# A change to a kernel

A Trainium2 kernel in raw Bass. Each change is traced through the code before it is run; then its result is given, and at the end why.

## The inputs

From the reference program:

~~~python
D_MODEL = 1024
BATCH = 1
SEQ = 256
DEPTH = 2
N_HEADS = 16
HEAD_DIM = D_MODEL // N_HEADS
ATTN_W = N_HEADS * HEAD_DIM
DIL_PAIRS = ((128, 1), (512, 4), (2048, 16))
N_DIL = len(DIL_PAIRS)
BLOCK = 128
KV_RANK = 256
N_IDX_HEADS = 8
IDX_DIM = 64
TOPK_MAX = 256
N_MEM = 256
N_CROSS_HEADS = 4
CROSS_HEAD_DIM = 64
CROSS_WIDTH = N_CROSS_HEADS * CROSS_HEAD_DIM
REL_BUCKETS = 32
REL_MAX_DIST = 2048
D_FF_DENSE = 2816
N_EXPERTS = 8
TOP_K_EXPERTS = 2
D_FF_EXPERT = 3584
RMS_EPS = 1e-6
NEG_INF = -1e30
A_IN = N_DIL * ATTN_W + 2 * ATTN_W + CROSS_WIDTH
B_IN = ATTN_W + KV_RANK + N_IDX_HEADS * IDX_DIM + IDX_DIM + N_IDX_HEADS + CROSS_WIDTH
OUT_IN = ATTN_W + CROSS_WIDTH
N_EVEN = (DEPTH + 1) // 2
N_ODD = DEPTH // 2
kernel_name = "hybrid_dilated_dsa_moe_decoder"
_drawn_inputs = setup_inputs
def setup_inputs(seed: int = 0) -> dict:
    key = jax.random.key(seed)
    ks = iter(jax.random.split(key, 32))
    nrm = lambda shape, fan_in: jax.random.normal(next(ks), shape, jnp.float32) * (fan_in ** -0.5)
    gain = lambda shape: 1.0 + 0.02 * jax.random.normal(next(ks), shape, jnp.float32)
    D = D_MODEL
    return {
        "x": jax.random.normal(next(ks), (BATCH, SEQ, D), jnp.float32),
        "mem": jax.random.normal(next(ks), (BATCH, N_MEM, D), jnp.float32),
        "rel_bias": 0.2 * jax.random.normal(next(ks), (REL_BUCKETS, N_HEADS), jnp.float32),
        "mem_norm": gain((D,)),
        "final_norm": gain((D,)),
        "mixer_norm": gain((DEPTH, D)),
        "ffn_norm": gain((DEPTH, D)),
        "w_mem_kv": nrm((DEPTH, D, 2 * CROSS_WIDTH), D),
        "w_out": nrm((DEPTH, OUT_IN, D), OUT_IN),
        "even_w_in": nrm((N_EVEN, D, A_IN), D),
        "even_w_gate": nrm((N_EVEN, D, D_FF_DENSE), D),
        "even_w_up": nrm((N_EVEN, D, D_FF_DENSE), D),
        "even_w_down": nrm((N_EVEN, D_FF_DENSE, D), D_FF_DENSE),
        "odd_w_in": nrm((N_ODD, D, B_IN), D),
        "odd_kv_norm": gain((N_ODD, KV_RANK)),
        "odd_w_uk": nrm((N_ODD, KV_RANK, N_HEADS, HEAD_DIM), KV_RANK),
        "odd_w_uv": nrm((N_ODD, KV_RANK, N_HEADS, HEAD_DIM), KV_RANK),
        "odd_w_router": nrm((N_ODD, D, N_EXPERTS), D),
        "odd_w_gate": nrm((N_ODD, N_EXPERTS, D, D_FF_EXPERT), D),
        "odd_w_up": nrm((N_ODD, N_EXPERTS, D, D_FF_EXPERT), D),
        "odd_w_down": nrm((N_ODD, N_EXPERTS, D_FF_EXPERT, D), D_FF_EXPERT),
    }
def setup_inputs(seed=0):
    import zlib
    import numpy as np
    out = dict(_drawn_inputs(seed))
    spreads = {}
    factors = {'mem_norm': 4.842, 'final_norm': 2.879, 'odd_kv_norm': 3.261}
    for name, (base, spread) in spreads.items():
        noise = np.random.default_rng([zlib.crc32(name.encode()), seed]).standard_normal(out[name].shape)
        drawn = base * np.exp(spread * noise) if base else spread * noise
        out[name] = __import__('jax').numpy.asarray(drawn.astype(out[name].dtype))
    for name, factor in factors.items():
        out[name] = (out[name] * factor).astype(out[name].dtype)
    return out
~~~

## The kernel

This version passes the check below. Parts that the changes do not touch are left out, as marked.

~~~python
import math
from contextlib import ExitStack
import numpy as np
import concourse.bass as bass
from concourse import mybir
F32 = mybir.dt.float32
F32R = mybir.dt.float32r
I32 = mybir.dt.int32
U32 = mybir.dt.uint32
ALU = mybir.AluOpType
ACT = mybir.ActivationFunctionType
AX_X = mybir.AxisListType.X
P = 128
D = 1024
DC = D // P
SEQ = 256
TT = SEQ // P
HEADS, HD = 16, 64
PAIRS = HEADS // 2
# ... lines 20 to 22 left out
EPS = 1e-6
# ... lines 24 to 28 left out
RANK = 256
RC = RANK // P
IDX_HEADS = 8
TOPK = min(256, SEQ // 4)
FF = 2816
FC = FF // P
EXPERTS = 8
FE = 3584
FT = 512
NT = FE // FT
CAP = 128
EXTRA = 2 * SEQ // (CAP + 1)
NPASS = EXPERTS + EXTRA
COLS = NPASS + 1
RING = 7
UNIT = 1024
HALF = 2 * UNIT
# ... lines 46 to 51 stand in the diff
G_MEM, G_MIX0, G_FFN0, G_MIX1, G_FFN1, G_KV, G_N = 0, 8, 16, 24, 32, 40, 42
def distance_buckets(n):
    half = BUCKETS // 2
# ... lines 55 to 58 left out
def shape_constants():
    c = np.zeros((P, C_N), np.float32)
    row, col = np.arange(P)[:, None], np.arange(P)[None, :]
    c[:, C_ID:C_ID + P] = row == col
# ... lines 63 to 73 left out
ORDER = [("gate", 0), ("up", 0)]
# ... lines 75 to 79 left out
FFN = [("gate", 0), ("up", 0)]
# ... lines 81 to 85 left out
class Units:
    def __init__(self):
        self.slot, self.previous, self.loads, self.at = [], [], [], {}
        last, loaded = [None] * SLOTS, [0] * SLOTS
        def add(key, slot, loads=1):
# ... lines 91 to 113 left out
U = Units()
# ... lines 115 to 130 left out
        self.kind = "cross" if self.cross else ("even", "odd")[l]
        self.mats = 1 if self.cross else self.nbr + 2
# ... lines 133 to 144 left out
def pair_at(l, g):
    return Pair(l, g // 2, g % 2)
def steps(l, engine, one):
    last = PAIRS // 2 - 3
    span = range(0, last + 1)
    with engine.Fori(0, last + 1) as i:
        for par in range(2):
            now = Pair(l, i, par, span)
            nxt = Pair(l, i + (par + 1) // 2, (par + 1) % 2, [k + (par + 1) // 2 for k in span])
            aft = Pair(l, i + 1, par, [k + 1 for k in span])
            one(now, nxt, aft)
    for g in range(2 * (last + 1), NPAIR):
        one(pair_at(l, g), *(pair_at(l, h) if h < NPAIR else None for h in (g + 1, g + 2)))
# ... lines 158 to 164 stand in the diff
    w_kv = (rows(w_mem_kv[0]), rows(w_mem_kv[1]))
    w_o = (rows(w_out[0]), rows(w_out[1]))
# ... lines 167 to 176 left out
    Q_X = (NBR + 2) * D
# ... lines 178 to 180 left out
    O_X = O_WI + IDX_HEADS
    with ExitStack() as ctx:
        def sb(name, shape, dt=F32):
            return ctx.enter_context(nc.sbuf_tensor(name, shape, dt))
        def sem(name):
            return ctx.enter_context(nc.semaphore(name))
        ps = ctx.enter_context(nc.psum_tensor("ps", [P, 8, 512], F32))
# ... lines 188 to 190 left out
        bias = big[:, 9216:13312].rearrange("p (h s) -> p h s", h=HEADS)
# ... lines 192 to 194 left out
        X = sb("X", [P, TT, D])
        XH = sb("XH", [P, TT, D])
# ... lines 197 to 201 left out
        gn = sb("gn", [P, G_N])
# ... lines 203 to 205 left out
        tmp = sb("tmp", [P, CAUSAL])
# ... lines 207 to 214 left out
        small = sb("small", [P, 64])
        qiT = sb("qiT", [P, 4, SEQ])
        kiT = sb("kiT", [P, SEQ])
        c_hi = sb("c_hi", [P, RC, SEQ], F32R)
        c_lo = sb("c_lo", [P, RC, SEQ], F32R)
        selm = sb("selm", [P, CAUSAL])
        rt = selm
        itab = sb("itab", [P, 4], I32)
        uidx = sb("uidx", [P, TT, 8], U32)
        nar = vT[0:8, :]
        ebuf = qT[0:HEADS, :, :, :].rearrange("h r b n -> h (r b n)")[:, 0:384]
# ... lines 226 to 228 left out
        iota = con[:, C_IOTA:C_IOTA + P]
        iota8 = con[:, C_IOTA:C_IOTA + 8]
        causal = con[:, C_MASK + 768:C_MASK + 1024]
        ss, ms, sd, rstd = (small[:, i:i + 2] for i in (0, 2, 4, 6))
# ... lines 233 to 235 left out
        cN = pn[:, :].rearrange("p (t r) -> p t r", t=TT)
        rl = z[:, 0:2 * CAUSAL].rearrange("p (r s) -> p r s", r=2)
# ... lines 238 to 248 left out
        Sg = pn[:, 0:256].rearrange("p (t s) -> p t s", t=TT)
        SG = pn[:, 256:512].rearrange("p (t s) -> p t s", t=TT)
        SGT = kiT[:, :]
        lg, sel, gate_e, oh0, oh1 = (rt[:, i:i + 16].rearrange("p (t k) -> p t k", t=2)
                                     for i in (0, 16, 32, 48, 64))
        top8 = rt[:, 80:96].rearrange("p (t k) -> p t k", t=2)
        idxf = rt[:, 96:112].rearrange("p (t k) -> p t k", t=2)
        slot1 = rt[:, 112:128].rearrange("p (t k) -> p t k", t=2)
        slotc = rt[:, 128:152].rearrange("p (t k) -> p t k", t=2)
        gatec = rt[:, 152:176].rearrange("p (t k) -> p t k", t=2)
# ... lines 259 to 265 stand in the diff
        s_ss, s_ms, s_sd, s_rstd, s_xh, s_ntr, s_nhi, s_nlo = map(
            sem, ("sum_squares", "mean_square", "root", "rstd", "normalised", "norm_turned", "norm_hi", "norm_lo"))
        s_xr = sem("residual_added")
        s_raw = [sem(f"raw_in{s}") for s in range(SLOTS)]
        s_hi, s_lo, s_used = map(sem, ("unit_hi", "unit_lo", "unit_used"))
        names = ("evacuated", "turned_v", "values", "scores", "scores_read", "masked", "max", "exp",
                 "added", "summed", "probs", "probs_turned", "probsT", "mixed", "mix_hi", "mix_lo", "dve_rden")
        s_at = [{n: sem(f"{n}{l}") for n in names} for l in range(2)]
        s_mp, s_me, s_mvt, s_mv = map(sem, ("mem_projected", "mem_evacuated", "mem_turned", "mem_values"))
        s_fs, s_fh, s_fhi, s_fa = map(sem, ("ffn_silu", "ffn_hidden", "ffn_hidden_hi", "ffn_hidden_lo"))
        s_wi, s_qie, s_wie = map(sem, ("idx_weights_turned", "idx_qk_sb", "idx_weights_sb"))
# ... lines 277 to 284 stand in the diff
        s_silu, s_h, s_ht, s_ehi, s_elo, s_y, s_cmb, s_xadd = map(
            sem, ("silu_done", "hidden", "hidden_turned", "hidden_hi", "hidden_lo", "y_out", "combined", "x_added"))
        s_fin, s_out, s_fgin = map(sem, ("final", "stored", "final_gain_in"))
        NORM_MEM, NORM_MIX0, NORM_FFN0, NORM_MIX1, NORM_FFN1, NORM_END = range(6)
        GCOL = (G_MEM, G_MIX0, G_FFN0, G_MIX1, G_FFN1)
        XR = {NORM_MIX0: 0, NORM_FFN0: 2, NORM_MIX1: 4, NORM_FFN1: 6}
# ... lines 291 to 320 left out
        def _(sp):
            def load(i, first, units, src, n=UNIT):
# ... lines 323 to 326 left out
                dst = raw[slot][:, 0:n].rearrange("p (c n) -> p c n", c=src.shape[1])
                sp.dma_start(dst, src).then_inc(s_raw[slot], 16)
            def mat(pair, m):
                l, g = pair.l, pair.g
                if pair.cross:
                    col = (Q_X, O_X)[l] + (g - PAIRS) * P
# ... lines 333 to 353 left out
            sp.dma_start(gn[:, :], gains).then_inc(s_con, 16)
# ... lines 355 to 359 left out
            def ffn_load(i, first, ns):
                kind, c0 = FFN[ns[0]]
                c = along(i, first, [FFN[n][1] for n in ns])
                src = ffn_w[kind][:, bass.ds(c, 1), :] if kind == "down" else ffn_w[kind][:, :, bass.ds(c * P, P)]
# ... lines 364 to 374 left out
            for half in range(2):
                dst = raw[U.slot[u]].rearrange("p (c n) -> p c n", c=DC)[:, :, half * HD:(half + 1) * HD]
                sp.dma_start(dst, w_in[1][:, :, O_KI:O_KI + HD]).then_inc(s_raw[U.slot[u]], 16)
# ... lines 378 to 383 left out
            def half_load(i, e):
                (kind, j), h = ORDER[i // 2], i % 2
                if kind == "down":
                    src = expert_w[kind][:, bass.ds(e * (FE // P) + 4 * j + 2 * h, 2), :]
                else:
                    src = expert_w[kind][:, bass.ds(e * DC + 4 * h, 4), j * FT:(j + 1) * FT]
                s = ring_slot(i)
                dst = ring[s].rearrange("p (c n) -> p c n", c=src.shape[1])
                sp.dma_start(dst, src).then_inc(s_ring[s], 16)
# ... lines 393 to 404 left out
            sp.wait_ge(s_isc, IDX_HEADS)
            sp.dma_start(fin_gain, bass.AP(final_norm.tensor, 0, [[0, P], [1, D]])).then_inc(s_fgin, 16)
# ... lines 407 to 410 left out
            sp.wait_ge(s_tab, 1)
            n_pass = sp.value_load(itab[0:1, 0:1], min_val=EXPERTS, max_val=NPASS)
            for k in range(EXTRA):
                e = sp.value_load(itab[0:1, 1 + k:2 + k], min_val=0, max_val=EXPERTS - 1)
                with sp.If(n_pass > EXPERTS + k):
                    for i in range(2 * TILES):
                        half_free(i, PASS_UNITS * (EXPERTS + k) + BASE)
                        half_load(i, e)
            sp.wait_ge(s_fin, TT)
            sp.dma_start(out_d, XH[:, :, :]).then_inc(s_out, 16)
            sp.wait_ge(s_out, 16)
# ... lines 422 to 433 stand in the diff
                    pool.wait_ge(s_at[0]["scores_read"], 2 * g - 1)
                for b in range(NBR):
                    m = con[:, C_MASK + b * 256:C_MASK + (b + 1) * 256].rearrange("p (o s) -> p o s", o=1)
                    nc.gpsimd.tensor_tensor(bmp[:, par, :, b, :], bias[:, bass.ds(2 * g, 2), :],
                                            m.broadcast_to([P, 2, 256]), ALU.add).then_inc(s_bm, 1)
# ... lines 439 to 444 left out
        def _(pe):
# ... lines 446 to 457 left out
            HS, MS, CS = (h_hi, h_lo), (m_hi, m_lo), (c_hi, c_lo)
            def tok(t):
                return slice(t * P, (t + 1) * P)
            def norm_turn(k):
                for c in range(DC):
                    if DC * k + c >= 4:
                        pe.wait_ge(s_nlo, DC * k + c - 3)
                    for t in range(TT):
                        if c == 0:
                            pe.wait_ge(s_xh, TT * k + t + 1)
                        last = tr(norm_bank(c)[:, tok(t)], XH[:, t, c * P:(c + 1) * P], ident)
                    last.then_inc(s_ntr, 1)
            def product(dst, w, src, kc, norm=None):
                for c in range(kc):
                    if norm is not None:
                        pe.wait_ge(s_nlo, DC * norm + c + 1)
                    last = mm3(dst, part(w, A_, c, A_), part(src, A_, c, A_), c == 0, c == kc - 1)
                last.then_inc(s_used, 1)
            def project(pair, m, norm=None):
                S = s_at[pair.l]
                n = pair.before() + m
# ... lines 479 to 484 stand in the diff
                S = s_at[pair.l]
                pe.wait_ge(S["evacuated"], pair.before() + pair.mats)
# ... lines 487 to 491 left out
            def scores(pair, hh):
# ... lines 493 to 496 left out
                elif not (isinstance(pair.g, int) and pair.g == 0):
# ... lines 498 to 528 left out
            def out_unit(l, ch):
                if ch == 0:
                    pe.wait_ge(s_at[l]["evacuated"], pair_at(l, NPAIR - 1).before() + 1)
# ... lines 532 to 585 left out
            mm(ps[0:HEADS, 2, 0:384], relb[:, :], con[0:BUCKETS, C_HOT:C_HOT + 384], start=True, stop=True).then_inc(s_e, 1)
            norm_turn(NORM_MEM)
            for n in range(8):
# ... lines 589 to 592 left out
                if n % 4 >= 2:
                    pe.wait_ge(s_me, n + 1)
                    v = 2 * (n // 4) + n % 2
                    if v:
                        pe.wait_ge(s_mv, v)
# ... lines 598 to 604 stand in the diff
            stream(0, NORM_MIX0)
            norm_turn(NORM_FFN0)
            def ffn_unit(i, first, ns, start=False, stop=False, norm=None):
                kind, c0 = FFN[ns[0]]
                c = along(i, first, [FFN[n][1] for n in ns])
                w = split(i, first, [U.at[("ffn", n)] for n in ns], 1 if kind == "down" else DC)
                par = c0 % 2
                if kind == "down":
# ... lines 613 to 635 left out
            def narrow(u, sb_count):
                product(ps[0:8, 7, 0:SEQ], split(0, 0, [u], DC, NARROW), HS, DC, NORM_FFN1 if sb_count == 2 else None)
                yield
                pe.wait_ge(s_nar, sb_count)
# ... lines 640 to 643 left out
            next(turning)
            for j in range(4):
# ... lines 646 to 660 stand in the diff
                mm(ps[:, h % 2, 0:P], qiT[r, h // 2, 0:P], kiT[r, 0:P], start=True, stop=True)
                mm(ps[:, h % 2, P:CAUSAL], qiT[r, h // 2, P:SEQ], kiT[r, :], start=True, stop=True).then_inc(s_isc, 1)
            pe.wait_ge(s_cch, 4)
            for c in range(RC):
# ... lines 665 to 671 stand in the diff
            norm_turn(NORM_FFN1)
            turning = narrow(U.at[("router", 0)], 2)
            next(turning)
            next(turning).then_inc(s_lg, 1)
            pe.wait_ge(s_sl, 1)
            mm(ps[:, 6, 0:8], tri, sel[:, 0, :], start=True, stop=True)
            mm(ps[:, 6, 8:16], ones, sel[:, 0, :], start=True, stop=False)
# ... lines 679 to 686 stand in the diff
                    for t in range(TT):
                        last = mm(ps[:, 5 + c // 4, (c % 4) * P:(c % 4 + 1) * P], XH[:, t, c * P:(c + 1) * P], Sg[:, t, :],
# ... lines 689 to 698 left out
            def expert_unit(u, p):
# ... lines 700 to 704 left out
                if kind == "down":
                    if q == 0:
                        pe.wait_ge(s_elo, NT * p + j + 2)
                    for hf in range(2):
                        last = mm3(ps[:, 2 + hf, :], part((e_hi, e_lo), A_, q, A_),
                                   part(w, A_, 0, slice(hf * 512, (hf + 1) * 512)), j == 0 and q == 0, j == NT - 1 and q == 3)
                else:
                    if q == 0:
                        pe.wait_ge(s_silu if kind == "gate" else s_h, NT * p + j + 1)
                    for k in range(2):
                        last = mm3(ps[:, 0 if kind == "gate" else 1, :], part((g_hi, g_lo), A_, 2 * q + k, A_),
                                   part(w, A_, k, A_), q == 0 and k == 0, q == 3 and k == 1)
                last.then_inc(s_used, 1)
            def turn_hidden(j, p):
                pe.wait_ge(s_h, NT * p + j + 2)
                pe.wait_ge(s_elo, NT * p + j + 1)
# ... lines 721 to 727 stand in the diff
                    kind, j = ORDER[u // 4]
                    if u % 4 == 0:
                        if kind == "up" and j:
                            turn_hidden(j - 1, p)
                        if kind == "gate" and j == 1:
                            combine(p)
                        if kind == "down" and j == 0:
                            pe.wait_ge(s_xadd, TT * p + 3)
                        if kind == "down" and j == NT - 1:
# ... lines 737 to 745 left out
        def _(act):
            A = nc.scalar.activation
# ... lines 748 to 757 left out
            def norm_stats(k):
                src = XH if k == NORM_MEM else X
# ... lines 760 to 764 left out
                elif k == NORM_END:
                    act.wait_ge(s_xadd, TT * n_pass_[0] + 3)
# ... lines 767 to 772 left out
                A(sd, ms, ACT.Sqrt).then_inc(s_sd, 1)
            def norm_hi(k):
                act.wait_ge(s_con, 32)
                dst = m_hi if k == NORM_MEM else h_hi
                for c in range(DC):
                    act.wait_ge(s_ntr, DC * k + c + 1)
                    A(dst[:, c, :], norm_bank(c), ACT.Copy,
                      scale=gn[:, GCOL[k] + c:GCOL[k] + c + 1]).then_inc(s_nhi, 1)
            def evac(pair, m):
# ... lines 782 to 789 left out
                dst = qT[:, pair.par, m, :] if m < pair.nbr else kT[:, pair.par, :] if m == pair.nbr else vT[:, :]
                nc.scalar.copy(dst, ps[:, pair.bank(m), 0:SEQ]).then_inc(S["evacuated"], 1)
# ... lines 792 to 804 left out
            def step(now, nxt, aft):
# ... lines 806 to 841 left out
                nc.scalar.copy(m_hi[:, bass.ds(now.g, 1), :].rearrange("p o n -> p (o n)"), ps[:, 6, 0:SEQ]).then_inc(S["mix_hi"], 1)
# ... lines 843 to 854 left out
            nc.scalar.copy(ebuf, ps[0:HEADS, 2, 0:384]).then_inc(s_eb, 1)
# ... lines 856 to 858 left out
            norm_stats(NORM_MIX0)
            for n in range(8):
# ... lines 861 to 864 left out
                else:
                    if q:
                        act.wait_ge(s_mvt, q)
                    nc.scalar.copy(vT[:, :], ps[:, 3 + n % 2, 0:SEQ]).then_inc(s_me, 1)
                    act.wait_ge(s_mvt, q + 1)
# ... lines 870 to 876 stand in the diff
            for n in range(4, SLOTS):
                hi(0, 0, [U.at[("ffn", n)]])
            norm_hi(NORM_FFN0)
            def silu(i, first, ns):
# ... lines 881 to 887 left out
                A(fsg[:, c0 % 2, :], ps[:, 4 + c0 % 2, 0:SEQ], ACT.Silu).then_inc(s_fs, 1)
# ... lines 889 to 905 left out
            norm_hi(NORM_MIX1)
            for n in range(SLOTS, 8):
                hi(0, 0, [U.at[("idx", n)]])
            def narrow_out(u, count):
                act.wait_ge(s_used, u + 1)
                nc.scalar.copy(nar, ps[0:8, 7, 0:SEQ]).then_inc(s_nar, 1)
            narrow_out(U.at[("idx", IDX_W)], 1)
            nc.scalar.copy(kiT[:, :], ps[:, 2, 0:SEQ])
# ... lines 914 to 930 stand in the diff
            stream(1)
            hi(0, 0, [U.at[("router", 0)]], NARROW)
            norm_stats(NORM_FFN1)
            norm_hi(NORM_FFN1)
            narrow_out(U.at[("router", 0)], 2)
            def expert_hi(u, p, before=None):
                i, slot = u // 2, u % SLOTS
                s = ring_slot(i)
                act.wait_ge(s_ring[s], 16 * (2 * TILES // RING * p + i // RING + 1))
                act.wait_ge(s_used, PASS_UNITS * p + BASE + u - SLOTS + 1)
# ... lines 941 to 949 stand in the diff
                for c in range(DC):
                    last = A(g_hi[:, c, :], ps[:, 5 + c // 4, (c % 4) * P:(c % 4 + 1) * P], ACT.Copy,
                             scale=gn[:, G_FFN1 + c:G_FFN1 + c + 1])
# ... lines 953 to 955 left out
                nc.scalar.copy(e_hi.rearrange("p k n -> p (k n)"), ps[:, 4, :]).then_inc(s_ehi, 1)
            def y_out(need):
# ... lines 958 to 963 stand in the diff
                    if u == 5:
                        y_out(PASS_UNITS * p + BASE)
                    if v >= 0 and v % 4 == 3:
                        kind, j = ORDER[v // 4]
                        if kind == "gate":
# ... lines 969 to 972 left out
                            A(esg, ps[:, 0, :], ACT.Silu).then_inc(s_silu, 1)
# ... lines 974 to 981 left out
        def _(dve):
# ... lines 983 to 989 left out
            def lo_mat(pair, m):
                if pair is not None and m < pair.mats:
                    lo(pair.idx, pair.span[0], pair.unit(m), width(pair, m))
            def rest_scaled(dst, src, gain, lead):
                return V.scalar_tensor_tensor(out=dst, in0=src, scalar=gain, in1=lead.bitcast(F32),
                                              op0=ALU.mult, op1=ALU.subtract)
            def norm_rows(k):
                src = XH if k == NORM_MEM else X
                dve.wait_ge(s_ss, k + 1)
                V.tensor_scalar(ms, ss, 1.0 / D, EPS, ALU.mult, ALU.add).then_inc(s_ms, 1)
                dve.wait_ge(s_sd, k + 1)
                V.reciprocal(rstd, sd).then_inc(s_rstd, 1)
# ... lines 1002 to 1004 left out
                for t in range(TT):
                    V.tensor_scalar(XH[:, t, :], src[:, t, :], rstd[:, t:t + 1], None, ALU.mult).then_inc(s_xh, 1)
# ... lines 1007 to 1012 left out
            def head_scores(pair, hh):
# ... lines 1014 to 1020 left out
                for t, (a, b) in enumerate(tiles):
                    src = score_banks(pair, hh, t)
# ... lines 1023 to 1026 left out
                    add = bmp[:, pair.par, hh, :, cols] if pair.l == 0 else bias[:, bass.ds(n, 1), cols]
# ... lines 1028 to 1031 left out
                if pair.kind == "odd":
                    V.tensor_tensor(zv[:, 0, :], zv[:, 0, :], selm[:, :], ALU.add).then_inc(S["masked"], 1)
# ... lines 1034 to 1037 left out
            def head_probs(pair, hh):
# ... lines 1039 to 1042 left out
                V.reciprocal(rden[:, hh, :], den[:, hh, :]).then_inc(S["dve_rden"], 1)
                src = pv[:, 0, :]
                if pair.nbr == NBR:
                    V.tensor_tensor(tmp[:, :], pv[:, 0, :], pv[:, 1, :], ALU.add).then_inc(S["added"], 1)
                    dve.wait_ge(S["added"], n + 1)
                    V.tensor_tensor(tmp[:, :], tmp[:, :], pv[:, 2, :], ALU.add).then_inc(S["summed"], 1)
                    dve.wait_ge(S["summed"], n + 1)
                    src = tmp[:, :]
# ... lines 1051 to 1055 left out
            def step(now, nxt, aft):
# ... lines 1057 to 1065 left out
                else:
# ... lines 1067 to 1072 left out
                    lo_mat(aft, 1)
                    lo_mat(aft, 2)
                    outs(lo, now, 2)
                if nxt is not None:
                    head_scores(nxt, 0)
                dve.wait_ge(S["mix_hi"], now.g + 1)
                rest(m_lo[:, bass.ds(now.g, 1), :].rearrange("p o n -> p (o n)"), ps[:, 6, 0:SEQ],
                     m_hi[:, bass.ds(now.g, 1), :].rearrange("p o n -> p (o n)")).then_inc(S["mix_lo"], 1)
                outs(lo, now, 3)
# ... lines 1082 to 1092 stand in the diff
                dve.wait_ge(s_used, need)
                for t in range(TT):
                    Xt = X[:, t, :].rearrange("p (k n) -> p k n", k=2)
                    V.tensor_tensor(Xt, Xt, banks(t), ALU.add).then_inc(s_xr, 1)
# ... lines 1097 to 1100 left out
            norm_rows(NORM_MIX0)
            for n in range(SLOTS, 8):
                lo(0, 0, [U.at[("mem", n)]])
            norm_lo(NORM_MIX0)
# ... lines 1105 to 1110 left out
            def hidden(i, first, ns):
# ... lines 1112 to 1118 left out
                V.tensor_tensor(fh[:, par, :], fsg[:, par, :], ps[:, 6 + par, 0:SEQ], ALU.mult).then_inc(s_fh, 1)
# ... lines 1120 to 1142 left out
            for n in range(SLOTS, 8):
                lo(0, 0, [U.at[("idx", n)]])
# ... lines 1145 to 1158 stand in the diff
                if h:
                    dve.wait_ge(s_acc, h)
                for t, (a, b) in enumerate(tiles):
                    w = wis[:, t, h:h + 1]
                    if h == 0:
                        last = V.tensor_scalar(scr[:, 0, a:b], rl[:, 0, a:b], w, None, ALU.mult)
                    else:
# ... lines 1166 to 1175 stand in the diff
                dve.wait_ge(s_acc, IDX_HEADS)
# ... lines 1177 to 1183 stand in the diff
                    last.then_inc(s_tk, 1)
                    dve.wait_ge(s_tk, n + 1)
# ... lines 1186 to 1190 left out
                V.tensor_scalar(scr[:, 1 - cur, :], scr[:, cur, :], -1e35, NEG, ALU.is_gt, ALU.mult).then_inc(s_tk, 1)
                dve.wait_ge(s_tk, n + 1)
                V.tensor_tensor(selm[:, 0:P], scr[:, 1 - cur, 0:P], causal[:, P:SEQ], ALU.add)
                V.tensor_tensor(selm[:, P:CAUSAL], scr[:, 1 - cur, P:CAUSAL], causal, ALU.add).then_inc(s_sel, 1)
# ... lines 1195 to 1201 left out
            def link(ins):
                chain[0] += 1
                ins.then_inc(s_rch, 1)
                dve.wait_ge(s_rch, chain[0])
            dve.wait_ge(s_lg, 1)
            V.tensor_copy(lg, ps[:, 7, 256:272].rearrange("p (t k) -> p t k", t=TT)).then_inc(s_tk, 1)
            n = TOPK_STEPS + 2
            dve.wait_ge(s_tk, n)
            for t in range(TT):
# ... lines 1211 to 1217 stand in the diff
            link(V.tensor_copy(idxf, uidx[:, :, :]))
            for t in range(TT):
                V.tensor_scalar(oh0[:, t, :], iota8, idxf[:, t, 0:1], None, ALU.is_equal)
# ... lines 1221 to 1264 stand in the diff
            V.memset(SGT, 0.0).then_inc(s_sgte, 1)
            dve.sem_inc(s_h, 1)
            dve.sem_inc(s_elo, 1)
            dve.sem_inc(s_xadd, 1)
            def expert_lo(u, p):
# ... lines 1270 to 1279 stand in the diff
                    last = rest_scaled(g_lo[:, c, :], ps[:, 5 + c // 4, (c % 4) * P:(c % 4 + 1) * P],
                                       gn[:, G_FFN1 + c:G_FFN1 + c + 1], g_hi[:, c, :])
# ... lines 1282 to 1285 left out
            def add_rows(p):
                for t in range(TT):
                    dve.wait_ge(s_cmb, TT * p + t + 1)
# ... lines 1289 to 1295 stand in the diff
            with dve.Fori(0, n_pass) as p:
                for u in range(PASS_UNITS):
                    v = u - SLOTS
                    if v >= 0 and v % 4 == 3:
                        kind, j = ORDER[v // 4]
                        if kind == "gate" and j:
                            hidden_lo(j - 1, p)
                        if kind == "up":
                            dve.wait_ge(s_silu, NT * p + j + 2)
                            dve.wait_ge(s_used, PASS_UNITS * p + BASE + v + 1)
                            V.tensor_tensor(eh, esg, ps[:, 1, :], ALU.mult).then_inc(s_h, 1)
                            if j == 0:
                                dve.wait_ge(s_S, p + 1)
# ... lines 1309 to 1323 left out
            for t in range(TT):
                V.tensor_tensor(XH[:, t, :], XH[:, t, :], fin_gain, ALU.mult).then_inc(s_fin, 1)
# ... lines 1326 to 1328 left out
def kernel(**inputs):
# ... lines 1330 to 1338 left out
    for name in _INS:
        arrays[f"in_{name}"] = given[name]
        args.append(nc.dram_tensor(f"in_{name}", given[name].shape, mybir.dt.from_np(given[name].dtype),
                                   kind="ExternalInput").ap())
# ... lines 1343 to 1346 left out
~~~

## The check

Each version is built for the chip and then run in the instruction-level simulator with its race detector on. The run must end, and the outputs must be finite and agree with the reference within bounds. A version can fail by a data race, a semaphore race, a deadlock, NaN or inf, wrong values, a read of memory that it has not written, or a refusal by the build. The simulator fills memory that was never written with NaN and refuses most reads of bytes that still belong to an earlier tile.

## Change 1, to the kernel above

~~~diff
--- before.py
+++ after.py
@@ -46,6 +46,7 @@
 SLOTS = 6
 OUT_IN_STEP = 5
 NARROW = DC * EXPERTS
+COPIES = 32
 CAUSAL = P + SEQ
 C_ID, C_MASK, C_TRI, C_ONES, C_IOTA, C_HOT = 0, 128, 1152, 1280, 1408, 1536
 C_N = C_HOT + 384
@@ -158,7 +159,7 @@
 def build(nc, x, mem, rel_bias, gains, final_norm, consts, w_mem_kv, w_out, even_w_in, even_w_gate,
           even_w_up, even_w_down, odd_w_in, odd_w_uk, odd_w_uv, odd_w_router, odd_w_gate, odd_w_up,
           odd_w_down, out):
-    scratch = nc.dram_tensor("bias_rows", [P, HEADS, 384], F32, kind="Internal").ap()
+    scratch = nc.dram_tensor("bias_rows", [COPIES, HEADS, 384], F32, kind="Internal").ap()
     def rows(w):
         return w.rearrange("(c p) n -> p c n", p=P)
     w_in = (rows(even_w_in[0]), rows(odd_w_in[0]))
@@ -259,7 +260,6 @@
         dlt, ex2, den2, g1, g2 = (rt[:, i:i + 2] for i in (176, 178, 180, 182, 184))
         over, pa, pb, pc = (rt[:, i:i + 8] for i in (192, 200, 208, 216))
         ind = rt[:, 224:248].rearrange("p (k e) -> p k e", k=EXTRA)
-        junk8 = rt[:, 248:256]
         tabf = rt[:, 256:260]
         s_x, s_con, s_mem, s_rel = map(sem, ("x_in", "consts_in", "mem_in", "rel_in"))
         s_e, s_eb, s_scrw, s_bias, s_bm = map(sem, ("rel_rows", "rel_rows_sb", "rows_out", "bias_in", "bias_masked"))
@@ -277,8 +277,8 @@
         s_cch, s_ctr, s_chi, s_clo, s_isc, s_rl, s_acc, s_sel, s_tk = map(
             sem, ("latent_chain", "latent_turned", "latent_hi", "latent_lo", "idx_scores", "idx_relu", "idx_added",
                   "keys_chosen", "topk_chain"))
-        s_nar, s_lg, s_ex2, s_rch, s_sl, s_rank, s_tab = map(
-            sem, ("narrow_sb", "logits", "gate_exp", "route_chain", "chosen", "ranked", "passes_known"))
+        s_cnt, s_nar, s_lg, s_ex2, s_rch, s_sl, s_rank, s_tab = map(
+            sem, ("counts_read", "narrow_sb", "logits", "gate_exp", "route_chain", "chosen", "ranked", "passes_known"))
         s_ring = [sem(f"ring_in{s}") for s in range(RING)]
         s_S, s_SG, s_gat, s_ghi, s_glo, s_sgt, s_sgte = map(
             sem, ("pick_ready", "put_ready", "gathered", "tokens_hi", "tokens_lo", "put_turned", "putT"))
@@ -422,12 +422,13 @@
         @block.gpsimd
         def _(pool):
             pool.wait_ge(s_eb, 1)
-            src = ebuf.rearrange("h (o j) -> h o j", o=1).broadcast_to([HEADS, P, 384])
+            src = ebuf.rearrange("h (o j) -> h o j", o=1).broadcast_to([HEADS, COPIES, 384])
             pool.dma_start(scratch.rearrange("p h j -> h p j"), src).then_inc(s_scrw, 16)
             pool.wait_ge(s_scrw, 16)
-            skew = bass.AP(scratch.tensor, P - 1, [[HEADS * 384 - 1, P], [384, HEADS], [1, 256]])
-            pool.dma_start(bias, skew).then_inc(s_bias, 16)
-            pool.wait_ge(s_bias, 16)
+            for p0 in range(0, P, COPIES):
+                skew = bass.AP(scratch.tensor, P - 1 - p0, [[HEADS * 384 - 1, COPIES], [384, HEADS], [1, 256]])
+                pool.dma_start(bias[p0:p0 + COPIES, :, :], skew).then_inc(s_bias, 16)
+            pool.wait_ge(s_bias, 16 * (P // COPIES))
             pool.wait_ge(s_con, 32)
             def mask_pair(g, par, first):
                 if not first:
@@ -479,6 +480,8 @@
                 if not (isinstance(n, int) and n < 2):
                     pe.wait_ge(S["evacuated"], n - 1)
                 src, kc = (CS, RC) if pair.kind == "odd" and m > 0 else (HS, DC)
+                if src is CS:
+                    pe.wait_ge(s_clo, RC)
                 w = split(pair.idx, pair.span[0], pair.unit(m), kc, width(pair, m))
                 product(ps[:, pair.bank(m), 0:SEQ], w, src, kc, norm)
             def turn_values(pair):
@@ -598,7 +601,8 @@
                     for t in range(TT):
                         last = tr(ps[:, 7, tok(t)], vT[:, tok(t)], ident)
                     last.then_inc(s_mvt, 1)
-            norm_turn(NORM_MIX0)
+                if n == 3:
+                    norm_turn(NORM_MIX0)
             pe.wait_ge(s_me, 8)
             pe.wait_ge(s_mv, 4)
             pe.wait_ge(s_eb, 1)
@@ -646,15 +650,18 @@
                 w = split(0, 0, [U.at[("idx", IDX_Q + j)]], DC)
                 product(ps[:, 3 + j // 2, (j % 2) * SEQ:(j % 2 + 1) * SEQ], w, HS, DC)
             next(turning).then_inc(s_wi, 1)
-            for n in range(2):
+            def latent(n):
                 w = split(0, 0, [U.at[("idx", IDX_C + n)]], 4)
                 for t in range(TT):
                     for c in range(4):
                         last = mm3(ps[:, 5 + t, 0:RANK], part(HS, A_, 4 * n + c, tok(t)), part(w, A_, c, A_),
                                    n == 0 and c == 0, n == 1 and c == 3, skip_group_check=True)
                 last.then_inc(s_used, 1)
-            pe.wait_ge(s_qie, 2)
+            latent(0)
             for h in range(IDX_HEADS):
+                if h == 2:
+                    latent(1)
+                pe.wait_ge(s_qie, 1 + h // 4)
                 if h >= 2:
                     pe.wait_ge(s_rl, h - 1)
                 r = slice(HD * (h % 2), HD * (h % 2) + HD)
@@ -665,7 +672,6 @@
                 for t in range(TT):
                     last = tr(ps[:, 2, c * SEQ + t * P:c * SEQ + (t + 1) * P], cN[:, t, c * P:(c + 1) * P], ident)
             last.then_inc(s_ctr, 1)
-            pe.wait_ge(s_clo, RC)
             pe.wait_ge(s_rl, IDX_HEADS)
             pe.wait_ge(s_wie, 1)
             stream(1)
@@ -679,8 +685,6 @@
             mm(ps[:, 6, 8:16], tri, sel[:, 1, :], start=False, stop=True)
             mm(ps[:, 6, 16:24], ones, sel[:, 0, :], start=True, stop=False)
             mm(ps[:, 6, 16:24], ones, sel[:, 1, :], start=False, stop=True).then_inc(s_rank, 1)
-            pe.wait_ge(s_tab, 1)
-            n_pass = pe.value_load(itab[0:1, 0:1], min_val=EXPERTS, max_val=NPASS)
             def gather(p):
                 pe.wait_ge(s_S, p + 1)
                 for c in range(DC):
@@ -721,7 +725,10 @@
                 for k in range(4):
                     last = tr(ps[:, 4, tok(k)], eh[:, tok(k)], ident)
                 last.then_inc(s_ht, 1)
+            pe.wait_ge(s_cnt, 1)
             gather(0)
+            pe.wait_ge(s_tab, 1)
+            n_pass = pe.value_load(itab[0:1, 0:1], min_val=EXPERTS, max_val=NPASS)
             with pe.Fori(0, n_pass) as p:
                 pe.wait_ge(s_glo, p + 1)
                 for u in range(PASS_UNITS):
@@ -870,7 +877,8 @@
                     nc.scalar.copy(vx[:, q, :, :].rearrange("p t n -> p (t n)"), ps[:, 7, 0:SEQ]).then_inc(s_mv, 1)
                 if n + SLOTS < 8:
                     hi(0, 0, [U.at[("mem", n + SLOTS)]])
-            norm_hi(NORM_MIX0)
+                if n == 3:
+                    norm_hi(NORM_MIX0)
             act.wait_ge(s_scrw, 16)
             stream(0)
             norm_stats(NORM_FFN0)
@@ -914,17 +922,17 @@
             for j in range(2):
                 act.wait_ge(s_used, U.at[("idx", IDX_Q + 2 * j + 1)] + 1)
                 nc.scalar.copy(qiT[:, 2 * j:2 * j + 2, :].rearrange("p a n -> p (a n)"), ps[:, 3 + j, :]).then_inc(s_qie, 1)
+            for h in range(IDX_HEADS):
+                act.wait_ge(s_isc, h + 1)
+                if h >= 2:
+                    act.wait_ge(s_acc, h - 1)
+                A(rl[:, h % 2, :], ps[:, h % 2, 0:CAUSAL], ACT.Relu, scale=HD ** -0.5).then_inc(s_rl, 1)
             act.wait_ge(s_used, U.at[("idx", IDX_C + 1)] + 1)
             for t in range(TT):
                 last = A((tmp, pts)[t][:, 0:RANK], ps[:, 5 + t, 0:RANK], ACT.Square, accum_out=ss[:, t:t + 1])
             last.then_inc(s_cch, 1)
             act.wait_ge(s_cch, 2)
             A(sd, ms, ACT.Sqrt).then_inc(s_cch, 1)
-            for h in range(IDX_HEADS):
-                act.wait_ge(s_isc, h + 1)
-                if h >= 2:
-                    act.wait_ge(s_acc, h - 1)
-                A(rl[:, h % 2, :], ps[:, h % 2, 0:CAUSAL], ACT.Relu, scale=HD ** -0.5).then_inc(s_rl, 1)
             act.wait_ge(s_ctr, 1)
             for c in range(RC):
                 A(c_hi[:, c, :], ps[:, 2, c * SEQ:(c + 1) * SEQ], ACT.Copy, scale=gn[:, G_KV + c:G_KV + c + 1]).then_inc(s_chi, 1)
@@ -941,9 +949,6 @@
                 nc.scalar.copy(w_hi[:, slot, :], ring[s][:, (u % 2) * UNIT:(u % 2 + 1) * UNIT]).then_inc(s_hi, 1)
             act.wait_ge(s_rch, 1)
             A(ex2, dlt, ACT.Exp).then_inc(s_ex2, 1)
-            act.wait_ge(s_tab, 1)
-            n_pass = act.value_load(itab[0:1, 0:1], min_val=EXPERTS, max_val=NPASS)
-            n_pass_ = [n_pass]
             act.sem_inc(s_silu, 1)
             def gathered(p):
                 act.wait_ge(s_gat, p + 1)
@@ -958,6 +963,9 @@
                 act.wait_ge(s_used, need)
                 nc.scalar.copy(ysb, ps[:, 2:4, :].rearrange("p k n -> p (k n)")).then_inc(s_y, 1)
             gathered(0)
+            act.wait_ge(s_tab, 1)
+            n_pass = act.value_load(itab[0:1, 0:1], min_val=EXPERTS, max_val=NPASS)
+            n_pass_ = [n_pass]
             with act.Fori(0, n_pass) as p:
                 for u in range(PASS_UNITS):
                     v = u - SLOTS
@@ -1082,11 +1090,12 @@
             def stream(l):
                 dve.sem_inc(s_at[l]["scores_read"], 1)
                 dve.sem_inc(s_at[l]["mix_lo"], 1)
-                for g in range(2):
-                    for m in range(pair_at(l, g).mats):
-                        lo_mat(pair_at(l, g), m)
+                for m in range(pair_at(l, 0).mats):
+                    lo_mat(pair_at(l, 0), m)
                 if l == 1:
                     choose_keys()
+                for m in range(pair_at(l, 1).mats):
+                    lo_mat(pair_at(l, 1), m)
                 head_scores(pair_at(l, 0), 0)
                 steps(l, dve, step)
             def residual(need, banks):
@@ -1145,14 +1154,6 @@
             dve.wait_ge(s_wi, 1)
             V.tensor_scalar(wis, ps[:, 7, 256:272].rearrange("p (t k) -> p t k", t=TT), IDX_HEADS ** -0.5, None,
                             ALU.mult).then_inc(s_wie, 1)
-            dve.wait_ge(s_cch, 1)
-            V.tensor_scalar(ms, ss, 1.0 / RANK, EPS, ALU.mult, ALU.add).then_inc(s_cch, 1)
-            dve.wait_ge(s_cch, 3)
-            V.reciprocal(rstd, sd).then_inc(s_wie, 1)
-            dve.wait_ge(s_wie, 2)
-            for t in range(TT):
-                last = V.tensor_scalar(cN[:, t, :], ps[:, 5 + t, 0:RANK], rstd[:, t:t + 1], None, ALU.mult)
-            last.then_inc(s_cch, 1)
             tiles = ((0, P), (P, CAUSAL))
             for h in range(IDX_HEADS):
                 dve.wait_ge(s_rl, h + 1)
@@ -1166,10 +1167,14 @@
                         last = V.scalar_tensor_tensor(out=scr[:, 0, a:b], in0=rl[:, h % 2, a:b], scalar=w,
                                                       in1=scr[:, 0, a:b], op0=ALU.mult, op1=ALU.add)
                 last.then_inc(s_acc, 1)
-            dve.wait_ge(s_chi, RC)
-            for c in range(RC):
-                rest_scaled(c_lo[:, c, :], ps[:, 2, c * SEQ:(c + 1) * SEQ], gn[:, G_KV + c:G_KV + c + 1],
-                            c_hi[:, c, :]).then_inc(s_clo, 1)
+            dve.wait_ge(s_cch, 1)
+            V.tensor_scalar(ms, ss, 1.0 / RANK, EPS, ALU.mult, ALU.add).then_inc(s_cch, 1)
+            dve.wait_ge(s_cch, 3)
+            V.reciprocal(rstd, sd).then_inc(s_wie, 1)
+            dve.wait_ge(s_wie, 2)
+            for t in range(TT):
+                last = V.tensor_scalar(cN[:, t, :], ps[:, 5 + t, 0:RANK], rstd[:, t:t + 1], None, ALU.mult)
+            last.then_inc(s_cch, 1)
             TOPK_STEPS = 2 * (TOPK // 8) + 1
             def choose_keys():
                 tiles = ((0, P), (P, CAUSAL))
@@ -1177,7 +1182,12 @@
                 V.tensor_tensor(scr[:, 1, 0:P], scr[:, 0, 0:P], causal[:, P:SEQ], ALU.add)
                 V.tensor_tensor(scr[:, 1, P:CAUSAL], scr[:, 0, P:CAUSAL], causal, ALU.add).then_inc(s_tk, 1)
                 cur, n = 1, 1
-                for _ in range(TOPK // 8):
+                for k in range(TOPK // 8):
+                    if k == 2:
+                        dve.wait_ge(s_chi, RC)
+                        for c in range(RC):
+                            rest_scaled(c_lo[:, c, :], ps[:, 2, c * SEQ:(c + 1) * SEQ], gn[:, G_KV + c:G_KV + c + 1],
+                                        c_hi[:, c, :]).then_inc(s_clo, 1)
                     dve.wait_ge(s_tk, n)
                     for t, (a, b) in enumerate(tiles):
                         last = V.max(ms8[:, t, :], scr[:, cur, a:b])
@@ -1211,7 +1221,9 @@
                 last = V.max(top8[:, t, :], lg[:, t, :])
             last.then_inc(s_tk, 1)
             dve.wait_ge(s_tk, n + 1)
-            link(V.tensor_tensor(dlt, top8[:, :, 1], top8[:, :, 0], ALU.subtract))
+            V.tensor_tensor(dlt, top8[:, :, 1], top8[:, :, 0], ALU.subtract)
+            V.memset(slotc, -1.0)
+            V.memset(gatec, 0.0)
             for t in range(TT):
                 last = V.max_index(uidx[:, t, :], top8[:, t, :], lg[:, t, :])
             link(last)
@@ -1221,44 +1233,50 @@
                 last = V.tensor_scalar(oh1[:, t, :], iota8, idxf[:, t, 1:2], None, ALU.is_equal)
             link(last)
             V.tensor_tensor(sel, oh0, oh1, ALU.add).then_inc(s_sl, 1)
+            dve.wait_ge(s_rank, 1)
+            rank = ps[:, 6, 0:16].rearrange("p (t k) -> p t k", t=TT)
+            link(V.scalar_tensor_tensor(out=slot1, in0=rank, scalar=1.0, in1=sel, op0=ALU.add, op1=ALU.mult))
+            link(V.tensor_scalar(slotc[:, :, 0:EXPERTS], slot1, 1.0, None, ALU.subtract))
+            def pick(p):
+                for t in range(TT):
+                    at = slotc[:, t, p:p + 1] if isinstance(p, int) else slotc[:, t, bass.ds(p, 1)]
+                    last = V.tensor_scalar(Sg[:, t, :], iota, at, None, ALU.is_equal)
+                last.then_inc(s_S, 1)
+            pick(0)
+            V.tensor_scalar(over, ps[:, 6, 16:24], CAP + 0.5, None, ALU.is_gt).then_inc(s_cnt, 1)
             dve.wait_ge(s_ex2, 1)
             link(V.tensor_scalar(den2, ex2, 1.0, None, ALU.add))
+            V.tensor_copy(pa[:, 0:1], over[:, 0:1])
+            V.tensor_tensor(pa[:, 1:8], over[:, 1:8], over[:, 0:7], ALU.add)
             link(V.reciprocal(g1, den2))
+            V.tensor_copy(pb[:, 0:2], pa[:, 0:2])
+            V.tensor_tensor(pb[:, 2:8], pa[:, 2:8], pa[:, 0:6], ALU.add)
+            for t in range(TT):
+                V.tensor_scalar(gate_e[:, t, :], oh0[:, t, :], g1[:, t:t + 1], None, ALU.mult)
             link(V.tensor_tensor(g2, ex2, g1, ALU.mult))
-            V.memset(slotc, -1.0)
-            V.memset(gatec, 0.0)
-            for t in range(TT):
-                last = V.tensor_scalar(gate_e[:, t, :], oh0[:, t, :], g1[:, t:t + 1], None, ALU.mult)
-            link(last)
+            V.tensor_copy(pc[:, 0:4], pb[:, 0:4])
+            V.tensor_tensor(pc[:, 4:8], pb[:, 4:8], pb[:, 0:4], ALU.add)
             for t in range(TT):
                 last = V.scalar_tensor_tensor(out=gatec[:, t, 0:EXPERTS], in0=oh1[:, t, :], scalar=g2[:, t:t + 1],
                                               in1=gate_e[:, t, :], op0=ALU.mult, op1=ALU.add)
             link(last)
-            dve.wait_ge(s_rank, 1)
-            rank = ps[:, 6, 0:16].rearrange("p (t k) -> p t k", t=TT)
-            link(V.scalar_tensor_tensor(out=slot1, in0=rank, scalar=1.0, in1=sel, op0=ALU.add, op1=ALU.mult))
-            V.tensor_scalar(slotc[:, :, 0:EXPERTS], slot1, 1.0, None, ALU.subtract)
-            link(V.tensor_scalar(over, ps[:, 6, 16:24], CAP + 0.5, None, ALU.is_gt))
-            src, dst = over, pa
-            for sh, nxt in ((1, pb), (2, pc), (4, None)):
-                V.tensor_copy(dst[:, 0:sh], src[:, 0:sh])
-                link(V.tensor_tensor(dst[:, sh:8], src[:, sh:8], src[:, 0:8 - sh], ALU.add))
-                src, dst = dst, nxt
             for k in range(EXTRA):
-                last = V.scalar_tensor_tensor(out=ind[:, k, :], in0=src, scalar=k + 1.0, in1=over,
-                                              op0=ALU.is_equal, op1=ALU.mult)
+                V.scalar_tensor_tensor(out=ind[:, k, :], in0=pc, scalar=k + 1.0, in1=over,
+                                       op0=ALU.is_equal, op1=ALU.mult)
+            link(V.tensor_scalar(tabf[:, 0:1], pc[:, 7:8], float(EXPERTS), None, ALU.add))
+            junks = [0]
+            def summed(a, add, b, into):
+                junk = tmp[:, junks[0]:junks[0] + 8]
+                junks[0] += 8
+                return V.scalar_tensor_tensor(out=junk, in0=a, scalar=1.0 if add is None else add, in1=b,
+                                              op0=ALU.mult if add is None else ALU.add, op1=ALU.mult, accum_out=into)
+            for k in range(EXTRA):
+                summed(iota8, None, ind[:, k, :], tabf[:, 1 + k:2 + k])
+                for t in range(TT):
+                    col = slice(EXPERTS + k, EXPERTS + k + 1)
+                    summed(slot1[:, t, :], 4.0 * SEQ, ind[:, k, :], slotc[:, t, col])
+                    last = summed(gatec[:, t, 0:EXPERTS], None, ind[:, k, :], gatec[:, t, col])
             link(last)
-            link(V.tensor_scalar(tabf[:, 0:1], src[:, 7:8], float(EXPERTS), None, ALU.add))
-            for k in range(EXTRA):
-                link(V.scalar_tensor_tensor(out=junk8, in0=iota8, scalar=1.0, in1=ind[:, k, :], op0=ALU.mult,
-                                            op1=ALU.mult, accum_out=tabf[:, 1 + k:2 + k]))
-                for t in range(TT):
-                    link(V.scalar_tensor_tensor(out=junk8, in0=slot1[:, t, :], scalar=4.0 * SEQ, in1=ind[:, k, :],
-                                                op0=ALU.add, op1=ALU.mult,
-                                                accum_out=slotc[:, t, EXPERTS + k:EXPERTS + k + 1]))
-                    link(V.scalar_tensor_tensor(out=junk8, in0=gatec[:, t, 0:EXPERTS], scalar=1.0, in1=ind[:, k, :],
-                                                op0=ALU.mult, op1=ALU.mult,
-                                                accum_out=gatec[:, t, EXPERTS + k:EXPERTS + k + 1]))
             link(V.tensor_scalar(slotc[:, :, EXPERTS:NPASS], slotc[:, :, EXPERTS:NPASS], 4.0 * SEQ + 1 + CAP, None,
                                  ALU.subtract))
             V.tensor_copy(itab[:, :], tabf).then_inc(s_tab, 1)
@@ -1270,10 +1288,6 @@
                 i, slot = u // 2, u % SLOTS
                 dve.wait_ge(s_hi, PASS_UNITS * p + BASE + u + 1)
                 rest(w_lo[:, slot, :], ring[ring_slot(i)][:, (u % 2) * UNIT:(u % 2 + 1) * UNIT], w_hi[:, slot, :]).then_inc(s_lo, 1)
-            def pick(p):
-                for t in range(TT):
-                    last = V.tensor_scalar(Sg[:, t, :], iota, slotc[:, t, bass.ds(p, 1)], None, ALU.is_equal)
-                last.then_inc(s_S, 1)
             def gathered(p):
                 dve.wait_ge(s_ghi, p + 1)
                 for c in range(DC):
@@ -1289,7 +1303,6 @@
                     b0 = (5, 2)[t]
                     V.tensor_tensor(X[:, t, :], X[:, t, :], ps[:, b0:b0 + 2, :].rearrange("p k n -> p (k n)"),
                                     ALU.add).then_inc(s_xadd, 1)
-            pick(0)
             gathered(0)
             dve.wait_ge(s_tab, 1)
             n_pass = dve.value_load(itab[0:1, 0:1], min_val=EXPERTS, max_val=NPASS)
~~~

### Trace

1. The hunks in order:
- `COPIES = 32`; `scratch` shrinks to [32, 16, 384]; `junk8` goes; semaphore `s_cnt` is added.
- gpsimd: one bias DMA becomes four, `s_bias` reaches 64.
- PE `project`: waits `s_clo` for odd m > 0.
- PE and ACT: `norm_turn(NORM_MIX0)` and `norm_hi(NORM_MIX0)` move into the memory loop at n == 3.
- PE: `latent(0)` before and `latent(1)` inside the index-head loop (banks 5, 6, 0, 1); `s_qie` wait becomes 1 + h // 4; the `s_clo` wait leaves.
- PE: `gather(0)` runs before `s_tab`, after `s_cnt`.
- ACT: relu loop before the latent squares; `gathered(0)` before `s_tab`.
- DVE: pair 1 lows after `choose_keys`; latent norm after the accumulation; `c_lo` inside `choose_keys` at k == 2; routing arithmetic regrouped, `pick(0)` early, scratch in `tmp`.

2. Does the skewed read give the same bias? Before: offset 127 + p(6144 − 1) + 384h + s, which is copy p, row h, column 127 − p + s. Now partition p0 + q reads 127 − p0 + q(6143) + 384h + s, which is copy q, column 127 − (p0 + q) + s. At p0 = 0, q = 0 the columns run 127..382. At p0 = 96, q = 31 they run 0..255. Copy q stays at most 31. The write source has the same count of 32. The four DMAs write disjoint partitions and the wait is 16 × 4 = 64, their full sum, so completion out of order is harmless. Closed by `pool.wait_ge(s_bias, 16 * (P // COPIES))`. DVE reaches `bmp` through `s_bm` after it.

3. Can the moved MIX0 norm deadlock? PE at n = 3 waits `s_me` 4 and `s_mv` 1, transposes (`s_mvt` 2), then enters `norm_turn(1)`. c = 0 needs `s_nlo` 5, already past. c = 4 needs `s_nlo` 9, from DVE `norm_lo(NORM_MIX0)`, which follows `lo` of memory units 6 and 7. Those need ACT `hi` at n = 0 and n = 1, before ACT's n = 3. ACT then runs `norm_hi`, whose `s_ntr` 9 comes from the first transposes. XH comes from DVE `norm_rows(NORM_MIX0)`, before those lows. No cycle.

4. Do the norm banks meet memory banks 3, 4, 7? `norm_bank` is left out. Printed hints: the norm of the memory runs right after the `relb` matmul into bank 2 with `s_eb` waited only later, and the first `s_nlo` that product n = 0 into bank 3 waits for is one, so 2 is outside it and 3 likely is too. The router product does the same for bank 7. Bank 4 is not settled by a printed line; a product in it for n = 5 would need it clear of norm reads. This remains a small open risk. Destinations are separate: `m_hi` for memory, `h_hi` for MIX0.

5. Index section. PE: `latent(0)` starts groups in banks 5 and 6; head matmuls use banks 0 and 1, so the start flag there clears nothing in 5 or 6. `latent(1)` continues with start false. `s_used` order stays C0, C1. Heads 0..3 read `qiT` planes 0 and 1, written by the first copy (`s_qie` 1); heads 4..7 wait 2. `kiT` is copied on ACT before that copy, and the Trainium skill's PSUM page calls the ScalarE queue strict FIFO with updates fired on completion. Closed by `pe.wait_ge(s_qie, 1 + h // 4)`.

6. Cross-engine cycle here? PE h = 2 needs `s_rl` 1; ACT needs `s_isc` 1, no latent. ACT h = 2 needs `s_acc` 1; DVE needs `s_rl` 1. DVE no longer waits `s_cch` before the heads, matching ACT's move. Afterwards: ACT square gives `s_cch` 1, DVE 2, ACT 3, DVE `cN` 4, PE transposes, `s_ctr`, ACT `s_chi` 2. No cycle. `s_wie` still receives wis first and the reciprocal second, so PE's `s_wie` 1 means bank 7 was read.

7. `c_lo` now comes after DVE starts `choose_keys`. TOPK = 64, so k runs 0..7 and k == 2 occurs. PE in `stream(1)` runs pair 0 m = 0 from HS, then stops at `s_clo` 2. DVE's pair 0 lows precede `choose_keys`; `choose_keys` needs only `s_acc`, `s_chi` and its own `s_tk` and `s_sel`. ACT's `c_hi` precedes its `stream(1)`. Pair 1 lows only wait on ACT's highs. No deadlock. `src is CS` compares the same tuple object, so the wait is emitted.

8. Can PE write bank 2 while DVE reads it for `c_lo`? Only the m = 0 projection precedes `s_clo`; its bank comes from the left-out `bank`. The scores and values of `stream(1)` need K or V, hence come after `s_clo`. The stream(0) start projects while norm banks are live, and the left-out code fixes the choice. Open, but limited to one product.

9. Does `choose_keys` keep its chain? The match of k = 1 carries `s_tk` n, and `dve.wait_ge(s_tk, n)` follows the inserted block. `c_lo` touches no `scr`. Pass.

10. Routing dependences on DVE need a wait, since the Trainium skill's VectorE page says its DRAIN does not make same-engine reads safe. `dlt` has no link of its own; ACT waits `s_rch` 1, now on the last `max_index`, later in the same FIFO. `idxf`, `oh0`, `oh1` are linked. `slot1` waits `s_rank`, which PE signals after `s_sl`, hence `sel` is complete. The `slotc` memset lies links earlier than its overwrite, and `slotc` is linked before `pick(0)`.

11. Next: `over` is followed by linked `den2`, then `pa` reads it. `pa` by linked `g1`, then `pb`. `pb` and `gate_e` by linked `g2`, then `pc` and `gatec`. Link, then `ind` reads `pc` and `over`. Link on `tabf`, then the sums read `ind`, `gatec`, `slot1`. The shifts 1, 2, 4 match the removed loop, ending in `pc`. Each link covers the earlier queue entries.

12. Junk: EXTRA = 512 // 129 = 3; 3 × (1 + 4) = 15 outputs of 8 = 120 columns of `tmp`, which has 384, all disjoint. `tmp` is its own tensor, last used by ACT's latent squares. The accumulators write distinct cells, and `link(last)` precedes the slot subtraction and the `itab` copy.

13. Early `gather(0)`: writes banks 5 and 6 while DVE read bank 6 for `rank` and `over`. `over` carries `s_cnt` and is the last read of bank 6; `rank` was linked. PE waits it before gathering. `Sg` is complete at `s_S` 1. ACT and DVE read 5 and 6 in `gathered(0)` only after `s_gat`; ACT waits nothing from DVE before it but `s_rch` 1, already met. The counted loads come after `s_tab` on both engines and before `Fori`. `n_pass_` is set before `NORM_END` uses it.

14. Legality: the `tmp` slices are SBUF fp32 [128, 8], `pick(0)` takes a [P, 1] slice. At most one PSUM input is used in each moved instruction.

15. Weighing: no certain fault. The riskiest new access is the gather into bank 6, closed by `pe.wait_ge(s_cnt, 1)`. Residual doubt lies in the unseen bank maps of steps 4 and 8, which would show as a PSUM race. The forecast is a pass.

Verdict before the run: it passes the check (chance of passing: 83 in 100).

### Result

The version failed with a data race.

~~~text
RaceCondition: Single-core race (core 0)
READ(small) without proper synchronization with prior op WRITE(small) which is DVE instruction #435, but this READ is only synchronized with DVE instructions through #433.
Prior Instruction I-8097 : DVE TensorScalarPtr wait:S[idx_weights_turned]>=1 out=[dt.float32@small_set+32:[[64, 128], [1, 16]]] in=[dt.float32@ps_set+3840:[[4096, 128], [1, 16]], 0.3535533905932738] op0=AluOpType.mult reverse0=False op1=AluOpType.bypass reverse1=False apply_transpose=False is_tensor_scalar_addr=False is_scalar_tensor_tensor=False is_tensor_tensor_scan=False negate_second_output=False  update:S[idx_weights_sb]++1
Current Instruction I-8099 : DVE TensorScalarPtr wait:S[idx_relu]>=1 out=[dt.float32@pr_set:[[1152, 128], [1, 128]]] in=[dt.float32@z_set:[[1152, 128], [1, 128]], dt.float32@small_set+32:[[64, 128], [1, 1]]] op0=AluOpType.mult reverse0=False op1=AluOpType.bypass reverse1=False apply_transpose=False is_tensor_scalar_addr=False is_scalar_tensor_tensor=False is_tensor_tensor_scan=False negate_second_output=False 
~~~

## Trying a fix

The message names two DVE instructions. The prior one, I-8097 (DVE #435), writes `wis` at small+32 and raises `s_wie` to 1. The current one, I-8099, is the h == 0 multiply; it waits only for `idx_relu` >= 1 and reads `small` while synchronized only through #433. Formerly `dve.wait_ge(s_wie, 2)`, placed for `rstd`, stood between them and covered the `wis` write too. The change moved the latent norm with that wait behind the accumulation loop. PE does not wait on `s_wie` before its index-score matmuls, so `s_rl` carries no order from it. The repair here supplies a DVE wait for count 1 before head 0. Asking for 2 there would deadlock, since the reciprocal follows the loop. The printed routing regrouping keeps a link or `s_rank` between its writers and readers.

~~~diff
--- before.py
+++ after.py
@@ -1155,4 +1155,5 @@
             V.tensor_scalar(wis, ps[:, 7, 256:272].rearrange("p (t k) -> p t k", t=TT), IDX_HEADS ** -0.5, None,
                             ALU.mult).then_inc(s_wie, 1)
+            dve.wait_ge(s_wie, 1)
             tiles = ((0, P), (P, CAUSAL))
             for h in range(IDX_HEADS):
~~~

The new wait needs only the increment of the `wis` write just before it, so it cannot deadlock, and it covers the scalar reads of all eight heads. The reciprocal's second increment is ordered after the wait, so counts 1 and 2 keep their meaning. No space or count changes. The remaining risk is a later fault hidden by this stop: a bank clash with the delayed `c_lo` read of bank 2, or a missed dependence in the routing part. A pass is likelier. Chance of passing: 82 in 100.

The patched version passed the check.

The run confirms the missing order and the placement: one wait on count 1 of `s_wie`, right after the write, and the whole check passes; the patched version was not run on a chip. It cures the fault. DVE waits only for its own write, so no order between engines is added and every part of the change stays. No other printed place needs the same mend.

## Why change 1 failed

The deciding rule: on VectorE a read after a write needs a wait that covers the write, or an explicit drain, between the two; the Trainium skill's VectorE page says that its DRAIN does not make such a read safe, and that a `[P,1]` statistic read as the scalar operand of the next op, with no semaphore between, came back stale. Before the change, `dve.wait_ge(s_wie, 2)` protected these lines, although it was written for `rstd`. A chip can be harmed too. If the `s_rl` wait stalls DVE long enough, the value would have landed, but nothing guarantees that (not run).

The trace in hindsight. Step 6 went wrong. It wrote "DVE no longer waits `s_cch` before the heads, matching ACT's move" and looked only for a cycle. It did not list `dve.wait_ge(s_wie, 2)`, which left with the same block, and it used `s_wie` only for PE's bank 7. It was assumed without checking that the moved waits served only the latent norm.

The printed hunk and the listing show the `wis` write followed, past only the `tiles` line, by `for h in range(IDX_HEADS):`, with `w = wis[:, t, h:h + 1]` and only an `s_rl` wait before its use at h = 0. Step 10 stated the very rule needed, but applied it to routing alone.

Step 15's "no certain fault" is therefore false: the order is missing on every schedule. The bank doubts of steps 4 and 8 were not faults named with a pair; the patched version changes nothing there, and its run reported no conflict.

To carry over. When a block with waits is moved within an engine's path, list each wait in it and ask which earlier writes it also covered. Then check that the operands now read next, `[P, 1]` scalars above all, still have a wait that orders the read after the write. It may be on the writer's own semaphore, on one that a later instruction of the same in-order engine raises on completion, or on one that another engine raises after it has waited for the write.
